# A change to a kernel

A Trainium2 kernel in raw Bass. Each change is traced through the code before it is run; then its result is given, and at the end why.

## The inputs

From the reference program:

~~~python
D_MODEL = 1024
BATCH = 1
SEQ = 256
DEPTH = 1
D_RNN = D_MODEL
RNN_HEADS = 8
RNN_BLOCK = D_RNN // RNN_HEADS
RNN_CONV = 4
RG_C = 8.0
ATT_HEADS = 8
HEAD_DIM = 128
ATT_WIDTH = ATT_HEADS * HEAD_DIM
Q_BLOCK = 128
D_FF = 3 * D_MODEL
FFN_CONV = 3
EPS = 1e-6
IN_SPLITS = (D_RNN, D_RNN, ATT_WIDTH, ATT_WIDTH, ATT_WIDTH, D_MODEL, D_MODEL)
D_IN = sum(IN_SPLITS)
MLA_HEADS = 8
MLA_Q_RANK = 256
MLA_KV_RANK = 128
MLA_NOPE = 64
MLA_ROPE = 32
MLA_V = 64
ROPE_THETA = 10000.0
DSA_HEADS = 8
DSA_KV_HEADS = 2
DSA_HEAD_DIM = 64
IDX_HEADS = 8
IDX_DIM = 32
IDX_TOPK_MAX = 256
N_EXPERTS = 32
TOP_K = 4
D_EXPERT = D_MODEL
SWIGLU_ALPHA = 1.702
SWIGLU_LIMIT = 7.0
NORM_EPS = 1e-6
NEG_INF = -1e30
MOE_BLOCK = 128
MIX_WIDTH = MLA_HEADS * MLA_V + DSA_HEADS * DSA_HEAD_DIM
IN_WIDTH = sum(IN_SPLITS_2)
_drawn_inputs = setup_inputs
def setup_inputs(seed=0):
    out = dict(first_inputs(seed))
    for name, value in second_inputs(seed + 1).items():
        if name != "x":
            out[name + "_2"] = value
    return out
def setup_inputs(seed=0):
    import zlib
    import numpy as np
    out = dict(_drawn_inputs(seed))
    spreads = {}
    factors = {'conv_b': 4.135,
     'rg_ba': 8.0,
     'rg_bx': 8.0,
     'q_norm_g': 5.075,
     'k_norm_g': 5.896,
     'ffn_conv_b': 4.924,
     'b_ada_2': 3.201,
     'g_pre_mix_2': 4.492,
     'g_post_mix_2': 22.261,
     'g_pre_ffn_2': 5.279,
     'g_post_ffn_2': 43.564,
     'g_q_a_2': 8.0,
     'g_kv_a_2': 8.0,
     'b_router_2': 8.0,
     'b_mlp1_2': 37.399,
     'b_mlp2_2': 64.0}
    for name, (base, spread) in spreads.items():
        noise = np.random.default_rng([zlib.crc32(name.encode()), seed]).standard_normal(out[name].shape)
        drawn = base * np.exp(spread * noise) if base else spread * noise
        out[name] = jnp.asarray(drawn.astype(out[name].dtype))
    for name, factor in factors.items():
        out[name] = (out[name] * factor).astype(out[name].dtype)
    return out
~~~

## The kernel

This version passes the check below. Parts that the changes do not touch are left out, as marked.

~~~python
from contextlib import ExitStack
import numpy as np
import concourse.bass as bass
from concourse import mybir
F32 = mybir.dt.float32
BF16 = mybir.dt.bfloat16
I32 = mybir.dt.int32
ALU = mybir.AluOpType
ACT = mybir.ActivationFunctionType
AX = mybir.AxisListType
S = 256
D = 1024
NK = 8
EPS = 1e-6
NEG = -1e30
NE = 32
CAP = 64
RING = 15
SLOT = 2048
COLS = {}
def _layout_cols():
    n = 0
    for name, w in (("c", 8), ("c2", 8), ("ada_b", 48), ("b_ada2", 48), ("norm1", 8), ("norm2", 8),
                    ("conv_w", 32), ("conv_b", 8), ("ba", 8), ("bx", 8), ("lam", 8), ("qg", 1), ("kg", 1),
                    ("fw", 144), ("fb", 48), ("pre_mix", 8), ("post_mix", 8), ("pre_ffn", 8),
                    ("post_ffn", 8), ("gq", 2), ("gkv", 1)):
        COLS[name] = (n, w)
        n += w
    return n
NCOL = _layout_cols()
CONST = {}
def _layout_consts():
    n = 0
    for name, w in (("ident", 128), ("ones", 128), ("nones", 128), ("negU", 128), ("uinc", 128), ("smask", 384),
                    ("sbias", 384), ("cbias", 384), ("iota", 256), ("freq", 1), ("sign", 1)):
        CONST[name] = (n, w)
        n += w
    return n
NCONST = _layout_consts()
def constants():
    c = np.zeros((128, NCONST), np.float32)
    def put(name, v):
        o, w = CONST[name]
        c[:, o:o + w] = v
# ... lines 45 to 60 left out
    fr = np.float32(10000.0) ** (-np.arange(half, dtype=np.float32) / np.float32(half))
# ... lines 62 to 64 left out
def two_pi_parts():
    rest = 2.0 * np.pi
    parts = []
    for _ in range(4):
        e = np.floor(np.log2(rest))
        q = 2.0 ** (e - 11)
        v = np.floor(rest / q) * q
        parts.append(float(v))
        rest -= v
    return parts
class Prog:
    ENGINES = ("pe", "act", "dve", "pool", "sp")
    def __init__(self, me, eng, semaphore):
        self.me, self.eng, self.semaphore = me, eng, semaphore
        self.new_semaphores("")
    def new_semaphores(self, suffix):
        self.sem = {e: self.semaphore("s_" + e + suffix) for e in self.ENGINES}
        self.restart()
    def restart(self):
        self.cnt = {e: 0 for e in self.ENGINES}
        self.seen = {}
    def wait(self, eng, *tokens):
        if eng != self.me:
            return
        for t in _flat(tokens):
            sem, val = (self.sem[t[0]], t[1]) if isinstance(t[0], str) else t
            if self.seen.get(id(sem), 0) < val:
                self.seen[id(sem)] = val
                self.eng.wait_ge(sem, val)
    def op(self, eng, fn, *tokens, inc=True):
        self.wait(eng, *tokens)
        if inc:
            self.cnt[eng] += 1
        if eng == self.me:
            made = fn(self.eng)
            if inc:
                made.then_inc(self.sem[eng], 1)
        return (eng, self.cnt[eng]) if inc else None
    def dma(self, eng, fn, sem, *tokens):
        self.wait(eng, *tokens)
        if eng == self.me:
            fn(self.eng).then_inc(sem, 16)
    def last(self, eng):
        return (eng, self.cnt[eng]) if self.cnt[eng] else None
    def begin_if(self, engines, load, limit):
        self.before, self.saw = dict(self.cnt), dict(self.seen)
        self.branch = ExitStack()
        if self.me in engines:
            self.branch.enter_context(self.eng.If(load(self.eng) > limit))
    def end_if(self, engines):
        self.branch.close()
        self.seen = self.saw
        if self.me in engines:
            with self.eng.Else():
                self.eng.wait_ge(self.sem[self.me], self.before[self.me])
                self.eng.sem_inc(self.sem[self.me], self.cnt[self.me] - self.before[self.me])
    def begin_loop(self, engines, load):
        self.restart()
        self.rounds = ExitStack()
        if self.me in engines:
            self.rounds.enter_context(self.eng.While(lambda: load(self.eng) > 0))
    def end_loop(self, load, clear, bar, go, again):
        if self.me == "sp":
            self.eng.wait_ge(bar, len(go))
            for s in clear:
                self.eng.sem_clear(s)
            self.eng.sem_clear(bar)
            with self.eng.If(load(self.eng) > 0):
                for dst, src, sem in again:
                    self.eng.dma_start(dst, src).then_inc(sem, 16)
            for s in go.values():
                self.eng.sem_inc(s, 1)
        elif self.me in go:
            self.eng.wait_ge(self.sem[self.me], self.cnt[self.me])
            self.eng.sem_inc(bar, 1)
            self.eng.wait_ge(go[self.me], 1)
            self.eng.sem_clear(go[self.me])
        self.rounds.close()
        self.restart()
def _flat(x):
    for t in x:
        if t is None:
            continue
        if isinstance(t, tuple):
            yield t
        else:
            yield from _flat(t)
def program(nc, a, out, stage=99):
    with ExitStack() as ctx:
        made = {}
        def sb(name, shape, dt=F32):
            if name not in made:
                made[name] = ctx.enter_context(nc.sbuf_tensor(name, shape, dt))
            return made[name]
        def psum(name):
            if name not in made:
                made[name] = ctx.enter_context(nc.psum_tensor(name, [128, 512], F32))
            return made[name]
        def sem(name):
            if name not in made:
                made[name] = ctx.enter_context(nc.semaphore(name))
            return made[name]
# ... lines 167 to 173 left out
def walk(me, eng, a, out, sb, psum, sem):
        P = Prog(me, eng, sem)
        serial = [False]
        def V(fn, *w):
            return P.op("dve", fn, P.last("dve") if serial[0] else None, *w)
        def A(fn, *w):
            return P.op("act", fn, *w)
        def G(fn, *w):
            return P.op("pool", fn, *w)
        def T(fn, *w, inc=False):
            return P.op("pe", fn, *w, inc=inc)
        ring = sb("ring", [128, RING, SLOT])
# ... lines 186 to 190 left out
        hT = sb("hT", [128, 8, 256])
        SCN = 14700
        scr = sb("scr", [128, SCN])
        B = [psum(f"bank{i}") for i in range(8)]
        def K(name, a0=0, a1=None):
            o, w = CONST[name]
            return con[:, o + a0:o + (w if a1 is None else a1)]
        def C(name, i=0, n=1):
            o, w = COLS[name]
            return col[:, o + i:o + i + n]
        used = [0]
        def carve(*dims):
            n = int(np.prod(dims))
            o = used[0]
            used[0] += n
            assert used[0] <= SCN, used[0]
            v = scr[:, o:o + n]
            if len(dims) == 2:
                v = v.rearrange("p (a b) -> p a b", a=dims[0])
            if len(dims) == 3:
                v = v.rearrange("p (a b c) -> p a b c", a=dims[0], b=dims[1])
            return v
        def fence():
            every = [P.last(e) for e in ("pe", "act", "dve", "pool")]
            for e in ("pe", "act", "dve", "pool"):
                P.wait(e, *every)
            used[0] = 0
        freed = {i: None for i in range(8)}
        turn = [0]
        pool_banks = [list(range(8))]
        def bank():
            lst = pool_banks[0]
            i = lst[turn[0] % len(lst)]
            turn[0] += 1
            return i, B[i], freed[i]
# ... lines 226 to 229 left out
        def slot_view(s, src, n):
            dst = ring[0:src.shape[0], s, 0:n]
            if len(src.shape) == 3:
                dst = dst.rearrange("p (a b) -> p a b", a=src.shape[1])
            return dst
        def load(src, n=SLOT):
            s = piece[0] % RING
            piece[0] += 1
            assert slot_free[s] is not False
            slot_use[s] += 16
            dst = slot_view(s, src, n)
            P.dma("sp", lambda e: e.dma_start(dst, src), slot_sem[s], slot_free[s])
            slot_free[s] = False
            return s, ring[:, s, 0:n], (slot_sem[s], slot_use[s])
        def done(s, token):
            slot_free[s] = token
        s_small = [sem(f"small{i}") for i in range(8)]
# ... lines 247 to 255 left out
        def rms(src, n, dim, sq, rst, width, *w):
            flat = src.rearrange("p a b -> p (a b)") if n > 1 else src
            sqf = sq.rearrange("p a b -> p (a b)") if n > 1 else sq
            t = A(lambda e: e.activation(sqf, flat, ACT.Square), *w)
            i, b, fr = bank()
            for k in range(n):
                rk = sq[:, k, :] if n > 1 else sq
                tt = T(lambda e, k=k, rk=rk: e.matmul(b[:, 0:width], K("ones"), rk, start=(k == 0), stop=(k == n - 1)),
                       t, fr, t_con, inc=(k == n - 1))
            t = A(lambda e: e.activation(rst, b[:, 0:width], ACT.Sqrt, bias=eps[:, 0:1], scale=1.0 / dim), tt, t_eps)
            freed[i] = t
            return V(lambda e: e.reciprocal(rst, rst), t)
# ... lines 268 to 270 left out
        def make_crep(src, *w):
            v = None
            for k in range(8):
                v = V(lambda e, k=k: e.tensor_scalar(crep[:, k, :], K("ones", 0, 32), src[:, k:k + 1], None, ALU.mult),
                      t_con, t_col, P.last("pe"), *w)
            return v
# ... lines 277 to 315 left out
        def tiles2(v, rhs, w, kn=8, b=None, fr=None):
            for j in range(2):
                for k in range(kn):
                    t = T(lambda e, j=j, k=k: e.matmul(b[:, 256 * j:256 * j + 256],
                                                       v[:, k * 256 + j * 128:k * 256 + j * 128 + 128],
                                                       rhs[:, k, :], start=(k == 0), stop=(k == kn - 1)),
                          fr, w, inc=(j == 1 and k == kn - 1))
            return t
# ... lines 324 to 336 left out
        def w_in(ci):
            s, v, tl = load(a["w_in"][ci])
            return s, v, tl
        def t_tile_chunk(ci):
            s, v, tl = w_in(ci)
            i, b, fr = bank()
            t = tiles2(v, hT, [tl, t_h], b=b, fr=fr)
            done(s, t)
            return i, b, t
# ... lines 346 to 409 left out
        def att2(h):
            i, b, t1 = att[h]
            w0, w1 = Wt[8][:, 0:384], Wt[9][:, 0:384]
            T(lambda e: e.matmul(b[:, 0:384], K("negU"), w1, start=False, stop=False, skip_group_check=True), t1)
            t = T(lambda e: e.matmul(b[:, 128:256], K("nones"), w1[:, 256:384], start=False, stop=True,
                                     skip_group_check=True), inc=True)
            t1 = V(lambda e: e.tensor_tensor(w0, b[:, 0:384], K("sbias"), ALU.add), t, P.last("act"))
            freed[i] = t1
            t1 = A(lambda e: e.activation(w0, w0, ACT.Exp), t1)
            att[h] = t1
        def att3(h):
            w0 = Wt[8][:, 0:384]
            i, b, fr = bank()
            T(lambda e: e.matmul(b[:, 0:256], vv[:, 0, h * 128:(h + 1) * 128], w0[:, 0:256], start=True, stop=False,
                                 skip_group_check=True), fr, att[h], t_v)
            t = T(lambda e: e.matmul(b[:, 128:256], vv[:, 1, h * 128:(h + 1) * 128], w0[:, 256:384], start=False,
                                     stop=True, skip_group_check=True), inc=True)
            t1 = V(lambda e: e.tensor_copy(qk[0][:, h, :], b[:, 0:256]), t)
            freed[i] = t1
            att[h] = t1
        def step(n):
            if n % 2 == 0:
                if n >= 2:
                    att3(n // 2 - 1)
                if n < 16:
                    att1(n // 2)
            else:
                att2(n // 2)
        def mixv(c):
            return mix[:, 2 * c:2 * c + 2, :].rearrange("p a b -> p (a b)")
# ... lines 440 to 527 left out
        t_m2 = ada(a["ada_w"], 2, 0, "ada_b", t_c)
        def project_add(w, src, t_src, blk, gate, scale=None):
            o = []
            for c in range(4):
# ... lines 532 to 541 left out
            return o
        P.wait("dve", t_m1, t_m2)
        t_x1 = project_add(a["w_out"], mix, [t_mix[c] for c in range(4)], 0, 16)
        fence()
# ... lines 546 to 614 left out
        cs = carve(256)
        dist, isc, selb = carve(384), carve(384), carve(384)
        W = [carve(512) for _ in range(6)]
# ... lines 618 to 632 left out
        t1 = V(lambda e: e.tensor_single_scalar(pci[:, 0, :], posc, 12, ALU.arith_shift_right), (s_p[1], 16))
        t1 = V(lambda e: e.tensor_single_scalar(pci[:, 1, :], posc, 4095, ALU.bitwise_and), t1)
        t = V(lambda e: e.tensor_copy(phi, pi[:, 0, :]), t)
        t = V(lambda e: e.tensor_copy(plo, pi[:, 1, :]), t)
        t1 = V(lambda e: e.tensor_copy(pcf[:, :, :], pci[:, :, :]), t1)
        for tt, o0, w in ((0, 0, 128), (1, 128, 256)):
# ... lines 639 to 644 left out
            t_dist = A(lambda e: e.activation(d, d, ACT.Abs), t2)
            P.wait("dve", t_dist)
        ang, r1, r2 = W[2][:, 0:256], W[2][:, 256:512], W[3][:, 0:256]
        r3 = W[3][:, 256:512]
        TP = two_pi_parts()
        t = V(lambda e: e.scalar_tensor_tensor(ang, phi, 4096.0, plo, ALU.mult, ALU.add), t)
        t = V(lambda e: e.tensor_scalar(ang, ang, K("freq"), None, ALU.mult), t, t_con)
        for _ in range(2):
# ... lines 653 to 666 left out
        t1 = V(lambda e: e.memset(halfpi[:, :], np.pi / 2))
        t2 = A(lambda e: e.activation(r1[64:96, :], ang[64:96, :], ACT.Abs), t)
        t2 = A(lambda e: e.activation(cs[64:96, :], r1[64:96, :], ACT.Sin, scale=-1.0, bias=halfpi[64:96, 0:1]),
               t2, t1)
        t3 = A(lambda e: e.activation(cs[96:128, :], ang[96:128, :], ACT.Sin), t)
        t_cs = V(lambda e: e.tensor_scalar(cs[96:128, :], cs[96:128, :], K("sign")[96:128, :], None, ALU.mult), t3)
        t_cs = [t_cs, t2]
        def chunk2(n):
            s, v, tl = load(a["w2in"][n])
            i, b, fr = bank()
            t = tiles2(v, hT, [tl, t_h], b=b, fr=fr)
            done(s, t)
            return i, b, t
        i, b, t = chunk2(4)
        t_qi = A(lambda e: e.activation(qi.rearrange("p a b -> p (a b)"), b[:, :], ACT.Copy), t)
        freed[i] = t_qi
        i, b, t = chunk2(5)
        t1 = A(lambda e: e.activation(ki, b[:, 0:256], ACT.Copy), t)
        t_ki = A(lambda e: e.activation(kd, b[:, 256:512], ACT.Copy), t)
        freed[i] = t_ki
        s, v, tl = load(a["wv"], 8 * 136)
        i, b, fr = bank()
        for tt in range(2):
# ... lines 690 to 697 left out
        freed[i] = t_w
# ... lines 699 to 717 left out
        def topk():
            for lo, hi in ((0, 128), (128, 384)):
                sv = isc[:, lo:hi]
                t = t_is
                for _ in range(8):
                    t = V(lambda e: e.max(m8, sv), t)
                    t = V(lambda e: e.match_replace(sv, m8, sv, -3e38), t)
            t = V(lambda e: e.tensor_scalar(selb, isc, -2e38, NEG, ALU.is_gt, ALU.mult), t)
            return V(lambda e: e.tensor_tensor(selb, selb, K("cbias"), ALU.add), t)
# ... lines 727 to 729 left out
        t1 = V(lambda e: e.tensor_copy(cqf, b[:, :]), t)
        freed[i] = t1
        t2 = rms(cq, 2, 256, W[0].rearrange("p (a b) -> p a b", a=2), W[1][:, 0:256], 256, t1)
# ... lines 733 to 736 left out
        t1 = V(lambda e: e.tensor_copy(ckv, b[:, 0:256]), t)
        t2 = V(lambda e: e.tensor_tensor(W[5][64:96, 0:256], b[64:96, 256:512], cs[64:96, :], ALU.mult), t, t_cs)
        t3 = V(lambda e: e.tensor_tensor(W[5][64:96, 256:512], b[96:128, 256:512], cs[96:128, :], ALU.mult), t)
        freed[i] = t3
        t3 = V(lambda e: e.tensor_tensor(W[5][64:96, 0:256], W[5][64:96, 0:256], W[5][64:96, 256:512], ALU.add),
               t2, t3)
        t_kr = V(lambda e: e.tensor_copy(kh[64:96, :, :],
                                         W[5][64:96, 0:256].unsqueeze(1).to_broadcast([32, 8, 256])), t3)
        t2 = rms(ckv, 1, 128, W[0][:, 0:256], W[1][:, 0:256], 256, t1, t_cq)
# ... lines 746 to 751 left out
        s, v, tl = load(a["qb"])
# ... lines 753 to 773 left out
        s, v, tl = load(a["kvb"], 1024)
# ... lines 775 to 783 left out
        for tt in range(2):
# ... lines 785 to 866 left out
        for c in range(4):
            s, v, tl = load(a["w_o"][c])
            i, b, fr = bank()
            t = tiles2(v, mix2, [tl, t_mx], b=b, fr=fr)
            done(s, t)
            t_mo = V(lambda e: e.tensor_copy(mo[:, 2 * c:2 * c + 2, :].rearrange("p a b -> p (a b)"), b[:, :]), t)
            freed[i] = t_mo
        t_r = rms(mo, 8, D, sq, W[0][:, 0:256], 256, t_mo, P.last("pe"))
        t1 = V(lambda e: e.tensor_tensor(mc[:, 8:16], modc[:, 1, 16:24], C("post_mix", 0, 8), ALU.mult))
        t2 = V(lambda e: e.tensor_tensor(mo, mo, W[0][:, 0:256].unsqueeze(1).to_broadcast([128, 8, 256]), ALU.mult),
# ... lines 877 to 885 left out
        fence()
        h4 = carve(2, 1024)
        acc = carve(2, 1024)
        lg, mk, gt, posm = carve(2, 32), carve(2, 32), carve(2, 32), carve(2, 32)
        tmp = [carve(2, 32) for _ in range(3)]
        sm = carve(32)
        mm8 = carve(2, 8)
        zer = carve(32)
        cntf = carve(32)
        gT = carve(2, 128)
        xe = [carve(512) for _ in range(3)]
        selT = [carve(256) for _ in range(3)]
        sel = [carve(2, 64) for _ in range(2)]
        selg = [carve(2, 128) for _ in range(2)]
        w0, w1, w2, aT, ysb = [carve(512) for _ in range(5)]
        b1h = carve(1024)[0:96].bitcast(BF16)
        sel96 = carve(1024)[0:96].bitcast(BF16)
        cnti = sb("cnti", [128, 33], I32)
        s_wr, v, tl = load(a["wr"], 256)
        i, b, fr = bank()
        for tt in range(2):
            for k in range(8):
                t = T(lambda e: e.matmul(b[:, 32 * tt:32 * tt + 32], hT[:, k, tt * 128:(tt + 1) * 128],
                                         v[:, k * 32:(k + 1) * 32], start=(k == 0), stop=(k == 7)),
                      fr, tl, inc=(tt == 1 and k == 7))
        done(s_wr, t)
        brt = sb("brt", [128, 32])
        P.dma("sp", lambda e: e.dma_start(brt[:, :], a["br"]), s_p[2])
# ... lines 914 to 916 left out
        freed[i] = t_lg
        t_z = V(lambda e: e.memset(zer, 0.0))
        t_g = []
        for tt in range(2):
            l = lg[:, tt, :]
# ... lines 922 to 925 left out
            t1 = V(lambda e: e.tensor_scalar(gtt, l, v4, 0.0, ALU.is_gt, ALU.add, accum_out=so[:, 0:1]), t)
            t2 = V(lambda e: e.tensor_scalar(eq, l, v4, None, ALU.is_equal), t)
            t2 = V(lambda e: e.tensor_tensor_scan(cum, eq, zer, 0.0, ALU.add, ALU.add), t2, t_z)
            t1 = V(lambda e: e.tensor_scalar(so[:, 1:2], so[:, 0:1], -1.0, 4.0, ALU.mult, ALU.add), t1)
# ... lines 930 to 937 left out
        i, b, fr = bank()
# ... lines 939 to 943 left out
        t1 = V(lambda e: e.tensor_tensor(posm, b[:, 0:64].rearrange("p (a b) -> p a b", a=2), mk, ALU.mult), t)
        t2 = V(lambda e: e.tensor_copy(cntf, b[:, 64:96]), t)
        freed[i] = t2
        t_pos = V(lambda e: e.tensor_scalar(posm, posm, -1.0, None, ALU.add), t1)
        t_ci = V(lambda e: e.tensor_copy(cnti[:, 0:32], cntf), t2)
        t_ci = V(lambda e: e.tensor_reduce(cnti[:, 32:33], cntf, AX.X, ALU.max), t2)
        for tt in range(2):
# ... lines 951 to 958 left out
        s_b2, vb2, tl = load(a["b2"], 1024)
        i, b, fr = bank()
        for tt in range(2):
# ... lines 962 to 964 left out
        freed[i] = t
        t_acc = []
        for tt in range(2):
            for q in range(2):
                i, b, fr = bank()
                t1 = T(lambda e: e.matmul(b[:, :], gT[0:32, tt, :], vb2[0:32, q * 512:(q + 1) * 512], start=True,
                                          stop=True), fr, tl, t, inc=True)
                t_acc.append(V(lambda e: e.tensor_copy(acc[:, tt, q * 512:(q + 1) * 512], b[:, :]), t1))
                freed[i] = t_acc[-1]
        done(s_b2, t1)
        s_b1, vb1, tl = load(a["b1"], 2048)
        t = tl
        for q in range(4):
            src = vb1[0:96, q * 512:(q + 1) * 512]
            fb, ff_ = w0[0:96, :], w1[0:96, :]
            hb16 = w2[0:96, 0:256].bitcast(BF16)
            dst = b1h[:, q * 512:(q + 1) * 512]
            t = V(lambda e: e.tensor_copy(hb16, src), t)
            t = V(lambda e: e.tensor_copy(dst[0:32], hb16[0:32]), t)
# ... lines 984 to 989 left out
            t = V(lambda e: e.tensor_copy(dst[64:96], ff_[64:96]), t)
        t_b1 = t
        done(s_b1, t)
        s_s, vs, tl = load(a["sel96"])
        t_s96 = V(lambda e: e.tensor_copy(sel96, vs[0:96, :]), tl)
        done(s_s, t_s96)
        fence_tokens = [P.last(e) for e in ("pe", "act", "dve")]
        for e_ in ("pe", "act", "dve"):
            P.wait(e_, fence_tokens, [freed[n] for n in range(8)])
        P.wait("sp", t_ci)
        for e_ in ("pe", "act", "dve"):
            P.wait(e_, t_ci, t_b1, t_s96, t_pos, t_g)
        serial[0] = False
        pool_banks[0] = [2, 3]
        hid = [B[0], B[1]]
        OUT = [[B[4], B[5]], [B[6], B[7]]]
        xe_free, selT_free, sel_free = [None] * 3, [None] * 3, [None] * 2
        hid_free, act_free, aT_free, y_free, w_free = [[None] for _ in range(5)]
        gathered = {}
        def gather(x, c):
            buf = 2 if c else x % 2
            i2 = c
            io = K("iota", 128 * c, 128 * c + 128)
            for tt in range(2):
                t1 = V(lambda e: e.tensor_scalar(sel[i2][:, tt, :], io[:, 0:64], posm[:, tt, x:x + 1], None,
                                                 ALU.is_equal), sel_free[i2], t_pos)
                t2 = V(lambda e: e.tensor_scalar(selg[i2][:, tt, :], io, posm[:, tt, x:x + 1], gt[:, tt, x:x + 1],
                                                 ALU.is_equal, ALU.mult), sel_free[i2], t_g)
            i, b, fr = bank()
            for k in range(8):
                for tt in range(2):
                    t = T(lambda e: e.matmul(b[:, 64 * k:64 * k + 64], h4[:, tt, k * 128:(k + 1) * 128],
                                             sel[i2][:, tt, :], start=(tt == 0), stop=(tt == 1)), fr, t1, t_h4,
                          inc=(k == 7 and tt == 1))
            t1 = A(lambda e: e.activation(xe[buf], b[:, :], ACT.Copy), t, xe_free[buf])
            freed[i] = t1
            i, b, fr = bank()
            for tt in range(2):
                t = T(lambda e: e.transpose(b[:, 128 * tt:128 * tt + 128], selg[i2][:, tt, :], K("ident")), fr, t2,
                      inc=(tt == 1))
            sel_free[i2] = t
            t2 = A(lambda e: e.activation(selT[buf], b[:, 0:256], ACT.Copy), t, selT_free[buf])
            freed[i] = t2
            gathered[x, c] = (t1, t2)
        def up(x, c, pieces_):
            buf = 2 if c else x % 2
            for n in range(2):
                for hf in range(2):
                    o0 = hf * 1024 + n * 512
                    T(lambda e: e.matmul(hid[n][64 * hf:64 * hf + 64, :], sel96[:, x * 64:(x + 1) * 64],
                                         b1h[:, o0:o0 + 512], start=True, stop=False, skip_group_check=True),
                      hid_free[0], t_b1, t_s96)
            for k in range(8):
                s, v, tl = pieces_[k]
                for n in range(2):
                    for hf in range(2):
                        o0 = hf * 1024 + n * 512
                        t = T(lambda e: e.matmul(hid[n][64 * hf:64 * hf + 64, :], xe[buf][:, k * 64:(k + 1) * 64],
                                                 v[:, o0:o0 + 512], start=False, stop=(k == 7),
                                                 skip_group_check=True),
                              tl, gathered[x, c][0], inc=(k == 7 and n == 1 and hf == 1))
            xe_free[buf] = t
            ts = []
            for n in range(2):
                hv = hid[n][:, :].rearrange("p (f two) -> p f two", two=2)
                sl = slice(256 * n, 256 * n + 256)
                tg = V(lambda e: e.tensor_scalar(w0[:, sl], hv[:, :, 0], 7.0, None, ALU.min), t, act_free[0])
                tl2 = V(lambda e: e.tensor_scalar(w1[:, sl], hv[:, :, 1], -7.0, 7.0, ALU.max, ALU.min), t)
                hid_free[0] = tl2
                tsg = A(lambda e: e.activation(w2[:, sl], w0[:, sl], ACT.Sigmoid, scale=1.702), tg, w_free[0])
                t3 = V(lambda e: e.scalar_tensor_tensor(w1[:, sl], w1[:, sl], 1.0, w0[:, sl], ALU.add, ALU.mult),
                       tg, tl2)
                ts.append(V(lambda e: e.tensor_tensor(w0[:, sl], w1[:, sl], w2[:, sl], ALU.mult), t3, tsg))
            w_free[0] = ts[-1]
            return ts
        first = [True]
        def down(x, c, ts, pieces_):
            buf = 2 if c else x % 2
            i, b, fr = bank()
            for q in range(4):
                t = T(lambda e: e.transpose(b[:, 128 * q:128 * q + 128], w0[:, 128 * q:128 * q + 128], K("ident")),
                      fr, ts[q // 2], inc=(q == 3))
            act_free[0] = t
            t = A(lambda e: e.activation(aT, b[:, :], ACT.Copy), t, aT_free[0])
            freed[i] = t
            i, b, fr = bank()
            for kt in range(8):
                s, v, tl = pieces_[kt // 2]
                q, hf = kt % 4, kt // 4
                for oh in range(2):
                    t1 = T(lambda e: e.matmul(b[64 * oh:64 * oh + 64, :],
                                              aT[:, 128 * q + 64 * hf:128 * q + 64 * hf + 64],
                                              v[:, (kt % 2) * 1024 + oh * 512:(kt % 2) * 1024 + oh * 512 + 512],
                                              start=(kt == 0), stop=(kt == 7), skip_group_check=True), fr, t, tl,
                           inc=(kt == 7 and oh == 1))
            aT_free[0] = t1
            t1 = A(lambda e: e.activation(ysb, b[:, :], ACT.Copy), t1, y_free[0])
            freed[i] = t1
            new = first[0]
            for tt in range(2):
                for oh in range(2):
                    t = T(lambda e: e.matmul(OUT[tt][oh][:, :], selT[buf][64 * oh:64 * oh + 64,
                                                                         tt * 128:(tt + 1) * 128],
                                             ysb[64 * oh:64 * oh + 64, :], start=new, stop=False,
                                             skip_group_check=True), t1, gathered[x, c][1],
                          inc=(tt == 1 and oh == 1))
            y_free[0] = t
            selT_free[buf] = t
            first[0] = False
        w1_v = a["w_mlp1"].rearrange("x (k p) n -> x k p n", p=128)
        w2_v = a["w_mlp2"].rearrange("x (m k p) n -> x m p k n", p=128, k=2)
        plan = []
        for x in range(NE):
            plan += [(w1_v[x, k], 1) for k in range(8)] + [(w2_v[x, m], 2) for m in range(4)]
        phase_sems = [sem(f"wl{n}") for n in range(RING)]
        slot_sem[:] = phase_sems
        slot_use[:] = [0] * RING
        again = []
        ahead = []
        for src, _ in plan[:RING]:
            s = piece[0] % RING
            ahead.append(load(src))
            again.append((slot_view(s, src, SLOT), src, phase_sems[s]))
        P.new_semaphores("_l")
        engines = ("pe", "act", "dve", "sp")
        def rest(e):
            return e.value_load(cnti[0:1, 32:33], min_val=-1000, max_val=256)
        P.begin_loop(engines, rest)
        t_pos = t_g = t_h4 = t_b1 = None
        t_s96 = []
        for n in range(8):
            freed[n] = None
        nload = [RING]
        def next_pieces(n):
            o = []
            while len(queue) < n:
                queue.append(load(plan[nload[0]][0]))
                nload[0] += 1
            for _ in range(n):
                o.append(queue.pop(0))
            return o
        queue = list(ahead)
        for s, _, _ in ahead:
            slot_free[s] = False
        gather(0, 0)
        for x in range(NE):
            p1 = next_pieces(8)
            p2 = next_pieces(4)
            ts = up(x, 0, p1)
            if x + 1 < NE:
                gather(x + 1, 0)
            down(x, 0, ts, p2)
            P.begin_if(("pe", "act", "dve"), lambda e: e.value_load(cnti[0:1, x:x + 1], min_val=-1000, max_val=256),
                       CAP)
            gather(x, 1)
            ts = up(x, 1, p1)
            down(x, 1, ts, p2)
            P.end_if(("pe", "act", "dve"))
            for s, _, _ in p1 + p2:
                done(s, P.last("pe"))
        serial[0] = True
        for tt in range(2):
            for q in range(2):
                V(lambda e: e.tensor_tensor(acc[:, tt, q * 512:(q + 1) * 512], OUT[tt][q][:, :],
                                            acc[:, tt, q * 512:(q + 1) * 512], ALU.add), P.last("pe"))
        P.wait("dve", P.last("act"), P.last("pe"))
        V(lambda e: e.tensor_scalar(posm, posm, -2.0 * CAP, None, ALU.add))
        V(lambda e: e.tensor_scalar(cntf, cntf, -2.0 * CAP, None, ALU.add))
        V(lambda e: e.tensor_copy(cnti[:, 0:32], cntf))
        V(lambda e: e.tensor_reduce(cnti[:, 32:33], cntf, AX.X, ALU.max))
        clear = [P.sem[e] for e in ("pe", "act", "dve")] + phase_sems
        go = {e: sem("go_" + e) for e in ("pe", "act", "dve")}
        P.end_loop(rest, clear, sem("bar"), go, again)
        ss = sm
        t_f = []
        for tt in range(2):
            t = A(lambda e: e.activation(h4[:, tt, :], acc[:, tt, :], ACT.Square, accum_out=ss[:, tt:tt + 1]))
            t = A(lambda e: e.activation(ss[:, 2 + tt:3 + tt], ss[:, tt:tt + 1], ACT.Sqrt, bias=eps[:, 0:1],
                                         scale=1.0 / D), t)
            t = V(lambda e: e.reciprocal(ss[:, 4 + tt:5 + tt], ss[:, 2 + tt:3 + tt]), t)
            t_f.append(V(lambda e: e.tensor_scalar(acc[:, tt, :], acc[:, tt, :], ss[:, 4 + tt:5 + tt], None,
                                                   ALU.mult), t))
        pool_banks[0] = list(range(8))
        for n in (4, 5, 6, 7):
            freed[n] = t_f
        for n in (0, 1, 2, 3):
            freed[n] = None
        t_c1 = V(lambda e: e.tensor_tensor(mc[:, 0:8], modc[:, 1, 40:48], C("post_ffn", 0, 8), ALU.mult))
        s_out = sem("s_out")
        for c in range(4):
            i, b, fr = bank()
# ... lines 1181 to 1192 left out
    def np_(n):
        return np.asarray(i[n])
    def cols(n):
        return np_(n).reshape(-1, 128).T
    def pieces(w, width=256):
        k, n = w.shape
        return np.ascontiguousarray(w.reshape(k // 128, 128, n // width, width).transpose(2, 1, 0, 3)).reshape(
            n // width, 128, k // 128 * width)
# ... lines 1201 to 1213 left out
    up = np_("ffn_up")[0].reshape(8, 128, 2, 24, 128)
# ... lines 1215 to 1242 left out
def kernel(**inputs):
# ... lines 1244 to 1247 left out
    for name, v in lay_out(inputs).items():
        arrays["in_" + name] = v
        aps[name] = nc.dram_tensor("in_" + name, v.shape, mybir.dt.from_np(v.dtype), kind="ExternalInput").ap()
    o = nc.dram_tensor("out_xT", (128, 8, 256), F32, kind="ExternalOutput").ap()
# ... lines 1252 to 1256 left out
~~~

## The check

Each version is built for the chip and then run in the instruction-level simulator with its race detector on. The run must end, and the outputs must be finite and agree with the reference within bounds. A version can fail by a data race, a semaphore race, a deadlock, NaN or inf, wrong values, a read of memory that it has not written, or a refusal by the build. The simulator fills memory that was never written with NaN and refuses most reads of bytes that still belong to an earlier tile. The race detector takes semaphore waits and drains, with what follows from them, as order. Queue order serves between TensorE's matmuls and transposes, except in the row-tile case below; on another engine it does not order a compute instruction's write after an earlier compute instruction's read, whatever the distance. It also counts as data races, when nothing orders them, two engines on one PSUM bank and 32-partition quadrant, reads included; two matmuls from different row tiles of one tiling mode into one bank and quadrant; and two Pool instructions in which different Q7 cores both read or both write the same 16 partitions, the cores being counted from each operand's start partition. A wait on an engine's compute instruction covers its earlier compute instructions. Most reads of SBUF or PSUM bytes last written under another tensor's name are refused, padding included.

## Change 1, to the kernel above

~~~diff
--- before.py
+++ after.py
@@ -106,18 +106,27 @@
             fn(self.eng).then_inc(sem, 16)
     def last(self, eng):
         return (eng, self.cnt[eng]) if self.cnt[eng] else None
-    def begin_if(self, engines, load, limit):
-        self.before, self.saw = dict(self.cnt), dict(self.seen)
+    def begin_if(self, engines, taken):
+        self.engines, self.before, self.saw = engines, dict(self.cnt), dict(self.seen)
         self.branch = ExitStack()
         if self.me in engines:
-            self.branch.enter_context(self.eng.If(load(self.eng) > limit))
-    def end_if(self, engines):
+            self.branch.enter_context(self.eng.If(taken))
+        self.full = None
+    def begin_else(self):
         self.branch.close()
-        self.seen = self.saw
-        if self.me in engines:
-            with self.eng.Else():
-                self.eng.wait_ge(self.sem[self.me], self.before[self.me])
-                self.eng.sem_inc(self.sem[self.me], self.cnt[self.me] - self.before[self.me])
+        self.full = self.cnt
+        self.cnt, self.seen = dict(self.before), dict(self.saw)
+        self.branch = ExitStack()
+        if self.me in self.engines:
+            self.branch.enter_context(self.eng.Else())
+    def end_if(self):
+        if self.full is None:
+            self.begin_else()
+        if self.me in self.engines and self.full[self.me] > self.cnt[self.me]:
+            self.eng.wait_ge(self.sem[self.me], self.cnt[self.me])
+            self.eng.sem_inc(self.sem[self.me], self.full[self.me] - self.cnt[self.me])
+        self.branch.close()
+        self.cnt, self.seen = self.full, self.saw
     def begin_loop(self, engines, load):
         self.restart()
         self.rounds = ExitStack()
@@ -893,11 +902,13 @@
         zer = carve(32)
         cntf = carve(32)
         gT = carve(2, 128)
-        xe = [carve(512) for _ in range(3)]
-        selT = [carve(256) for _ in range(3)]
+        xe = [[carve(512), carve(512)] for _ in range(2)]
+        selT = [[carve(256), carve(256)] for _ in range(2)]
+        xg = carve(512)
         sel = [carve(2, 64) for _ in range(2)]
         selg = [carve(2, 128) for _ in range(2)]
-        w0, w1, w2, aT, ysb = [carve(512) for _ in range(5)]
+        w0, w1, w2 = [carve(512) for _ in range(3)]
+        actb = [w0, carve(512)]
         b1h = carve(1024)[0:96].bitcast(BF16)
         sel96 = carve(1024)[0:96].bitcast(BF16)
         cnti = sb("cnti", [128, 33], I32)
@@ -1000,102 +1011,116 @@
         for e_ in ("pe", "act", "dve"):
             P.wait(e_, t_ci, t_b1, t_s96, t_pos, t_g)
         serial[0] = False
-        pool_banks[0] = [2, 3]
-        hid = [B[0], B[1]]
+        HID = [[B[0], B[1]], [B[2], B[3]]]
         OUT = [[B[4], B[5]], [B[6], B[7]]]
-        xe_free, selT_free, sel_free = [None] * 3, [None] * 3, [None] * 2
-        hid_free, act_free, aT_free, y_free, w_free = [[None] for _ in range(5)]
-        gathered = {}
+        spare = hT[:, :, :].rearrange("p a b -> p (a b)")
+        aT = [spare[:, 0:512], spare[:, 512:1024]]
+        ysb = [spare[:, 1024:1536], spare[:, 1536:2048]]
+        tok = {}
         def gather(x, c):
-            buf = 2 if c else x % 2
-            i2 = c
             io = K("iota", 128 * c, 128 * c + 128)
+            xb, sb_ = xe[c][x % 2], selT[c][x % 2]
             for tt in range(2):
-                t1 = V(lambda e: e.tensor_scalar(sel[i2][:, tt, :], io[:, 0:64], posm[:, tt, x:x + 1], None,
-                                                 ALU.is_equal), sel_free[i2], t_pos)
-                t2 = V(lambda e: e.tensor_scalar(selg[i2][:, tt, :], io, posm[:, tt, x:x + 1], gt[:, tt, x:x + 1],
-                                                 ALU.is_equal, ALU.mult), sel_free[i2], t_g)
-            i, b, fr = bank()
-            for k in range(8):
-                for tt in range(2):
-                    t = T(lambda e: e.matmul(b[:, 64 * k:64 * k + 64], h4[:, tt, k * 128:(k + 1) * 128],
-                                             sel[i2][:, tt, :], start=(tt == 0), stop=(tt == 1)), fr, t1, t_h4,
-                          inc=(k == 7 and tt == 1))
-            t1 = A(lambda e: e.activation(xe[buf], b[:, :], ACT.Copy), t, xe_free[buf])
-            freed[i] = t1
-            i, b, fr = bank()
+                t_s = V(lambda e: e.tensor_scalar(sel[c][:, tt, :], io[:, 0:64], posm[:, tt, x:x + 1], None,
+                                                  ALU.is_equal), tok.get(("sel", c)))
             for tt in range(2):
-                t = T(lambda e: e.transpose(b[:, 128 * tt:128 * tt + 128], selg[i2][:, tt, :], K("ident")), fr, t2,
-                      inc=(tt == 1))
-            sel_free[i2] = t
-            t2 = A(lambda e: e.activation(selT[buf], b[:, 0:256], ACT.Copy), t, selT_free[buf])
-            freed[i] = t2
-            gathered[x, c] = (t1, t2)
-        def up(x, c, pieces_):
-            buf = 2 if c else x % 2
-            for n in range(2):
+                t_sg = V(lambda e: e.tensor_scalar(selg[c][:, tt, :], io, posm[:, tt, x:x + 1],
+                                                   gt[:, tt, x:x + 1], ALU.is_equal, ALU.mult), tok.get(("selg", c)))
+            for tt in range(2):
                 for hf in range(2):
-                    o0 = hf * 1024 + n * 512
-                    T(lambda e: e.matmul(hid[n][64 * hf:64 * hf + 64, :], sel96[:, x * 64:(x + 1) * 64],
-                                         b1h[:, o0:o0 + 512], start=True, stop=False, skip_group_check=True),
-                      hid_free[0], t_b1, t_s96)
-            for k in range(8):
-                s, v, tl = pieces_[k]
+                    t = T(lambda e: e.matmul(B[3][64 * hf:64 * hf + 64, :], sel[c][:, tt, :],
+                                             h4[:, tt, hf * 512:(hf + 1) * 512], start=(tt == 0), stop=(tt == 1),
+                                             skip_group_check=True), t_s, freed[3], inc=(tt == 1 and hf == 1))
+            tok["sel", c] = t
+            t_xg = A(lambda e: e.activation(xg, B[3][:, :], ACT.Copy), t, tok.get("xg"))
+            for tt in range(2):
+                t = T(lambda e: e.transpose(B[2][:, 128 * tt:128 * tt + 128], selg[c][:, tt, :], K("ident")), t_sg,
+                      freed[2], inc=(tt == 1))
+            tok["selg", c] = t
+            t_sT = V(lambda e: e.tensor_copy(sb_, B[2][:, 0:256]), t, tok.get(("selT", c, x % 2)))
+            freed[2] = t_sT
+            for q in range(4):
+                t = T(lambda e: e.transpose(B[3][:, 128 * q:128 * q + 128], xg[:, 128 * q:128 * q + 128],
+                                            K("ident")), t_xg, inc=(q == 3))
+            tok["xg"] = t
+            t_xe = A(lambda e: e.activation(xb, B[3][:, :], ACT.Copy), t, tok.get(("xe", c, x % 2)))
+            freed[3] = t_xe
+            tok["gathered", c, x] = (t_xe, t_sT)
+        def up(x, cs, pieces_):
+            for c in cs:
                 for n in range(2):
                     for hf in range(2):
                         o0 = hf * 1024 + n * 512
-                        t = T(lambda e: e.matmul(hid[n][64 * hf:64 * hf + 64, :], xe[buf][:, k * 64:(k + 1) * 64],
-                                                 v[:, o0:o0 + 512], start=False, stop=(k == 7),
-                                                 skip_group_check=True),
-                              tl, gathered[x, c][0], inc=(k == 7 and n == 1 and hf == 1))
-            xe_free[buf] = t
+                        T(lambda e: e.matmul(HID[c][n][64 * hf:64 * hf + 64, :], sel96[:, x * 64:(x + 1) * 64],
+                                             b1h[:, o0:o0 + 512], start=True, stop=False, skip_group_check=True),
+                          [freed[0], freed[1]] if c == 0 else [freed[2], freed[3]])
+            o = []
+            for k in range(8):
+                s, v, tl = pieces_[k]
+                xo = 128 * (k % 4) + 64 * (k // 4)
+                for c in cs:
+                    for n in range(2):
+                        for hf in range(2):
+                            o0 = hf * 1024 + n * 512
+                            t = T(lambda e: e.matmul(HID[c][n][64 * hf:64 * hf + 64, :],
+                                                     xe[c][x % 2][:, xo:xo + 64], v[:, o0:o0 + 512], start=False,
+                                                     stop=(k == 7), skip_group_check=True),
+                                  tl, tok["gathered", c, x][0], inc=(c == cs[-1] and n == 1 and hf == 1))
+                o.append(t)
+            return o
+        def act(c, t):
             ts = []
             for n in range(2):
-                hv = hid[n][:, :].rearrange("p (f two) -> p f two", two=2)
+                hv = HID[c][n][:, :].rearrange("p (f two) -> p f two", two=2)
                 sl = slice(256 * n, 256 * n + 256)
-                tg = V(lambda e: e.tensor_scalar(w0[:, sl], hv[:, :, 0], 7.0, None, ALU.min), t, act_free[0])
+                tg = V(lambda e: e.tensor_scalar(actb[c][:, sl], hv[:, :, 0], 7.0, None, ALU.min), t,
+                       tok.get(("actb", c)), tok.get("w"))
                 tl2 = V(lambda e: e.tensor_scalar(w1[:, sl], hv[:, :, 1], -7.0, 7.0, ALU.max, ALU.min), t)
-                hid_free[0] = tl2
-                tsg = A(lambda e: e.activation(w2[:, sl], w0[:, sl], ACT.Sigmoid, scale=1.702), tg, w_free[0])
-                t3 = V(lambda e: e.scalar_tensor_tensor(w1[:, sl], w1[:, sl], 1.0, w0[:, sl], ALU.add, ALU.mult),
-                       tg, tl2)
-                ts.append(V(lambda e: e.tensor_tensor(w0[:, sl], w1[:, sl], w2[:, sl], ALU.mult), t3, tsg))
-            w_free[0] = ts[-1]
-            return ts
-        first = [True]
-        def down(x, c, ts, pieces_):
-            buf = 2 if c else x % 2
-            i, b, fr = bank()
+                tsg = A(lambda e: e.activation(w2[:, sl], actb[c][:, sl], ACT.Sigmoid, scale=1.702), tg, tok.get("w"))
+                t3 = V(lambda e: e.scalar_tensor_tensor(w1[:, sl], w1[:, sl], 1.0, actb[c][:, sl], ALU.add,
+                                                        ALU.mult), tg, tl2)
+                freed[2 * c + n] = tl2
+                ts.append((sl, t3, tsg))
+            o = [V(lambda e: e.tensor_tensor(actb[c][:, sl], w1[:, sl], w2[:, sl], ALU.mult), t3, tsg)
+                 for sl, t3, tsg in ts]
+            tok["w"] = o
+            return o
+        def turn_act(c, ts):
             for q in range(4):
-                t = T(lambda e: e.transpose(b[:, 128 * q:128 * q + 128], w0[:, 128 * q:128 * q + 128], K("ident")),
-                      fr, ts[q // 2], inc=(q == 3))
-            act_free[0] = t
-            t = A(lambda e: e.activation(aT, b[:, :], ACT.Copy), t, aT_free[0])
-            freed[i] = t
-            i, b, fr = bank()
+                t = T(lambda e: e.transpose(B[2 + c][:, 128 * q:128 * q + 128], actb[c][:, 128 * q:128 * q + 128],
+                                            K("ident")), freed[2 + c], ts[q // 2], inc=(q == 3))
+            tok["actb", c] = t
+            t = A(lambda e: e.activation(aT[c], B[2 + c][:, :], ACT.Copy), t, tok.get(("aT", c)))
+            freed[2 + c] = t
+            return t
+        def down(x, cs, ta, pieces_, new):
+            o = []
             for kt in range(8):
                 s, v, tl = pieces_[kt // 2]
                 q, hf = kt % 4, kt // 4
-                for oh in range(2):
-                    t1 = T(lambda e: e.matmul(b[64 * oh:64 * oh + 64, :],
-                                              aT[:, 128 * q + 64 * hf:128 * q + 64 * hf + 64],
-                                              v[:, (kt % 2) * 1024 + oh * 512:(kt % 2) * 1024 + oh * 512 + 512],
-                                              start=(kt == 0), stop=(kt == 7), skip_group_check=True), fr, t, tl,
-                           inc=(kt == 7 and oh == 1))
-            aT_free[0] = t1
-            t1 = A(lambda e: e.activation(ysb, b[:, :], ACT.Copy), t1, y_free[0])
-            freed[i] = t1
-            new = first[0]
-            for tt in range(2):
-                for oh in range(2):
-                    t = T(lambda e: e.matmul(OUT[tt][oh][:, :], selT[buf][64 * oh:64 * oh + 64,
-                                                                         tt * 128:(tt + 1) * 128],
-                                             ysb[64 * oh:64 * oh + 64, :], start=new, stop=False,
-                                             skip_group_check=True), t1, gathered[x, c][1],
-                          inc=(tt == 1 and oh == 1))
-            y_free[0] = t
-            selT_free[buf] = t
-            first[0] = False
+                for c in cs:
+                    for oh in range(2):
+                        t = T(lambda e: e.matmul(B[2 + c][64 * oh:64 * oh + 64, :],
+                                                 aT[c][:, 128 * q + 64 * hf:128 * q + 64 * hf + 64],
+                                                 v[:, (kt % 2) * 1024 + oh * 512:(kt % 2) * 1024 + oh * 512 + 512],
+                                                 start=(kt == 0), stop=(kt == 7), skip_group_check=True), ta[c], tl,
+                              inc=(kt % 2 == 1 and c == cs[-1] and oh == 1))
+                if kt % 2:
+                    o.append(t)
+            for c in cs:
+                tok["aT", c] = t
+                ty = A(lambda e: e.activation(ysb[c], B[2 + c][:, :], ACT.Copy), o[-1], tok.get(("y", c)))
+                freed[2 + c] = ty
+                for tt in range(2):
+                    for oh in range(2):
+                        t = T(lambda e: e.matmul(OUT[tt][oh][:, :],
+                                                 selT[c][x % 2][64 * oh:64 * oh + 64, tt * 128:(tt + 1) * 128],
+                                                 ysb[c][64 * oh:64 * oh + 64, :], start=(new and c == 0), stop=False,
+                                                 skip_group_check=True), ty, tok["gathered", c, x][1],
+                              inc=(tt == 1 and oh == 1))
+                tok["y", c] = t
+                tok["selT", c, x % 2] = t
+            return o
         w1_v = a["w_mlp1"].rearrange("x (k p) n -> x k p n", p=128)
         w2_v = a["w_mlp2"].rearrange("x (m k p) n -> x m p k n", p=128, k=2)
         plan = []
@@ -1115,8 +1140,6 @@
         def rest(e):
             return e.value_load(cnti[0:1, 32:33], min_val=-1000, max_val=256)
         P.begin_loop(engines, rest)
-        t_pos = t_g = t_h4 = t_b1 = None
-        t_s96 = []
         for n in range(8):
             freed[n] = None
         nload = [RING]
@@ -1131,22 +1154,50 @@
         queue = list(ahead)
         for s, _, _ in ahead:
             slot_free[s] = False
-        gather(0, 0)
+        many = {}
+        def lists(x):
+            gather(x, 0)
+            n = {}
+            for me_ in ("pe", "act", "dve"):
+                if P.me == me_:
+                    n[me_] = P.eng.value_load(cnti[0:1, x:x + 1], min_val=-1000, max_val=256) > CAP
+            many[x] = n.get(P.me)
+            P.begin_if(("pe", "act", "dve"), many[x])
+            gather(x, 1)
+            P.end_if()
+        lists(0)
         for x in range(NE):
+            if x + 1 < NE:
+                lists(x + 1)
             p1 = next_pieces(8)
+            P.begin_if(("pe",), many[x])
+            tk = up(x, (0, 1), p1)
+            P.begin_else()
+            up(x, (0,), p1)
+            P.end_if()
+            for (s, _, _), t in zip(p1, tk):
+                done(s, t)
+            tok["xe", 0, x % 2] = tok["xe", 1, x % 2] = tk[-1]
+            ta = {}
+            ts = act(0, tk[-1])
+            P.begin_if(("act", "dve", "pe"), many[x])
+            t1_ = act(1, tk[-1])
+            ta[1] = turn_act(1, t1_)
+            P.end_if()
+            freed[2] = [freed[2], P.last("dve")]
+            ta[0] = turn_act(0, ts)
             p2 = next_pieces(4)
-            ts = up(x, 0, p1)
-            if x + 1 < NE:
-                gather(x + 1, 0)
-            down(x, 0, ts, p2)
-            P.begin_if(("pe", "act", "dve"), lambda e: e.value_load(cnti[0:1, x:x + 1], min_val=-1000, max_val=256),
-                       CAP)
-            gather(x, 1)
-            ts = up(x, 1, p1)
-            down(x, 1, ts, p2)
-            P.end_if(("pe", "act", "dve"))
-            for s, _, _ in p1 + p2:
-                done(s, P.last("pe"))
+            P.begin_if(("pe", "act"), many[x])
+            td = down(x, (0, 1), ta, p2, x == 0)
+            P.begin_else()
+            down(x, (0,), ta, p2, x == 0)
+            P.end_if()
+            for (s, _, _), t in zip(p2, td):
+                done(s, t)
+            for n in (2, 3):
+                freed[n] = P.last("act")
+            for c in (0, 1):
+                tok["y", c] = tok["selT", c, x % 2] = tok["aT", c] = P.last("pe")
         serial[0] = True
         for tt in range(2):
             for q in range(2):
~~~

### Trace

1. The hunks in order.
- `begin_if`/`begin_else`/`end_if`: an If with a real Else. `cnt` and `seen` are restored for the Else, and the shorter Else is padded with increments.
- Carves: `xe` and `selT` become 2x2, `xg` is new, `actb` has two buffers, `aT` and `ysb` leave `scr`.
- Body: `HID` uses banks 0-3 and `OUT` banks 4-7. `aT` and `ysb` lie in `hT`. Dictionary `tok` holds tokens. `gather`, `up`, `act`, `turn_act` and `down` are rewritten.
- The removed `t_pos = ... = None` lines go with the removed names in the waits.
- Loop: `lists(x)`, `many[x]`, and branches around `up`, `act(1)` and `down`.

2. Space in `scr`, in floats. h4, acc 4096; lg, mk, gt, posm 256; tmp 192; sm, mm8, zer, cntf 112; gT 256: 4912. xe 2048, selT 1024, xg 512: 8496. sel 256, selg 512: 9264. w0-w2 and the second `actb` 2048: 11312. b1h, sel96 2048: 13360. That is under `SCN = 14700`.

3. Does writing `aT` and `ysb` into `hT` meet a late reader? The last printed reads of `hT` are the router matmuls on PE. Before the loop, `P.wait(e_, fence_tokens, ...)` makes ACT wait for PE's last count, which covers them. ACT writes all 512 columns of each view before PE reads them. Closed.

4. `gather(x, c)`. Each of `B[3]`'s two 64-partition halves gets two accumulating matmuls, tt=0 with start and tt=1 without, in quadrants 0-1 and 2-3. The Trainium skill's PSUM page makes the zero region a bank times the quadrants written, so one half does not clear the other. ACT copies to `xg`, the transposes back into `B[3]` wait `t_xg`, and `xe` is copied after them. Piece k sits at `128 * (k % 4) + 64 * (k // 4)`: k=0 at 0, k=3 at 384, k=4 at 64, k=7 at 448. Half hf holds columns hf*512 onward on partitions 64*hf, so transposing block q gives k=q in columns 0-63 and k=q+4 in columns 64-127. The indices agree.

5. Buffers in `gather`. DVE rewrites `sel[c]` after `tok["sel", c]` and `selg[c]` after `tok["selg", c]`; `xg` waits for the PE transposes through `tok["xg"]`. Bank 3 waits `freed[3]` and bank 2 waits `freed[2]`. When the branch of `lists` is skipped, the Else first waits for each engine's own count and then adds the difference, so a token of the full count still implies that engine's earlier work. No gap here.

6. Branch around `up`. In the If, `inc=(c == cs[-1] and n == 1 and hf == 1)` gives one increment per k, 8 in all. The Else, with `cs=(0,)`, also gives 8. The padding is 0, and `tk` from the If is valid in both. `up` writes nothing into `tok`, and its Else reads `tok["gathered", 0, x]`, made by the unconditional `gather(x, 0)`. This one balances.

7. `act(0)`, then `act(1)` in a branch. DVE's write of `w1` for c=1 could follow the c=0 product that reads `w1`. The preceding `tg` waits `tok.get("w")`, which is c=0's two products, and ACT's `w2` write waits it too. `turn_act(1)` into bank 3 waits `freed[3]`, the second DVE read. `turn_act(0)` into bank 2 waits `P.last("dve")`. No conflict.

8. Ring, 15 slots. x=0 pops 12 of the 15 ahead. x=1 needs 8, so 5 loads go to the slots of the first five pieces of `ahead`, released by `tk[0..4]`. Its p2 loads the slots of the next four, released by `tk[5..7]` and `td[0]`. Middle trips repeat this distance and the last stops with the plan. The assertion in `load` holds.

9. Branch around `down`, counts. Let PE's count before it be p and ACT's be a. If, `cs=(0, 1)`: the eight `kt` steps give p+1 to p+4 (odd `kt`). Then c=0: the ACT copy makes a+1 and the OUT matmuls make p+5. Then c=1: a+2 and p+6. Else, `cs=(0,)`: p+1 to p+4, a+1, p+5, then padding of 1 on PE and 1 on ACT. Totals agree and `td` holds p+1 to p+4 in both.

10. Do tokens leak between the two traces? `begin_else` restores `self.cnt` and `self.seen`, but `tok` is a Python dictionary of `walk` that nothing restores. The If trace ends c=0 with
`tok["y", c] = t`
so `tok["y", 0] = ("pe", p+5)`. The Else trace then calls `down(x, (0,), ...)` and evaluates
`ty = A(lambda e: e.activation(ysb[c], ...), o[-1], tok.get(("y", c)))`
with `o[-1] = ("pe", p+4)` and `tok["y", 0] = ("pe", p+5)`. Python evaluates that argument at this call, after the If trace has overwritten it.

11. Is this wait emitted? ACT's restored `seen` comes from before the branch, where nothing above p had been waited for on PE's semaphore. `P.wait` sees less than p+5 and emits `wait_ge(sem[pe], p+5)` in ACT's Else.

12. Can PE reach p+5 in the Else? Its fifth increment hangs on the last OUT matmul, `inc=(tt == 1 and oh == 1)`, and every OUT matmul waits `ty = ("act", a+1)`. That increment belongs to the ACT copy waiting for p+5. PE's padding `sem_inc` comes after those matmuls in PE's stream. No other instruction raises either semaphore. ACT waits for PE's p+5 while PE waits for ACT's a+1: a closed cycle.

13. Does the Else run? The condition is `cnti[x] > CAP` with CAP 64. There are 256 tokens with 4 choices each, 1024 assignments over 32 experts. All 32 above 64 would need more than 2048, so some expert takes the Else on the first round, whatever the router biases. At the first such x the cycle is met.

14. Could the simulator refuse something sooner? `many[x]` is a comparison built once from a `value_load` and used in up to four Ifs; `cnti` is not rewritten until the end of the round, after `P.last("pe")` and `P.last("act")` are waited for. Whether the builder keeps that register alive is not shown. `OUT` starts with `new and c == 0`, first at x=0 in either branch, once per bank. Each OUT bank receives one row tile per oh, since `OUT[tt][oh]` pairs oh with its own bank. Nothing printed fails earlier.

15. Weighing. The cycle in step 12 is certain on every schedule at the first expert with at most 64 tokens. No race, space fault or uninitialised read was found before it. The forecast is a hang inside the expert loop.

Verdict before the run: it deadlocks (chance of passing: 3 in 100).

### Result

The version deadlocked.

~~~text
DeadlockException: Deadlock detected!
simulate(): machine quiescent with 23 timeline(s) still parked — deadlock:
  Core 0: ACT waits for PE, PE waits for ACT.
  The program has branches, so an instruction said to be still to come may never run.
  Core 0: ACT is stuck at I-12558 (Activation, kernel.py:1112): s_pe_l (Sem151) is 26 and must be >= 27. PE I-3253 (Matmult, kernel.py:1031) adds 1 on each pass of its loop, and PE is stuck in that loop at I-3555; 1219 more instructions would add to it.
  Core 0: PE is stuck at I-3555 (Matmult, kernel.py:1116): s_act_l (Sem152) is 14 and must be >= 15. ACT I-12487 (Activation, kernel.py:1035) adds 1 on each pass of its loop, and ACT is stuck in that loop at I-12558; 515 more instructions would add to it.
  Core 0: PL is stuck at I-18035 (EventSemaphore): barrier_Pool_Activation_PE_DVE_SP_gather (Sem96) is 0 and mu
~~~

## Trying a fix

Steps 10 to 12 found it: ACT at 1112 wants `s_pe_l` 27 (p+5, now 26), PE at 1116 wants `s_act_l` 15 (a+1, now 14). The Else needs the pre-branch `tok["y", 0]`; dropping the write in `down` supplies that, since the loop sets it afterwards.

~~~diff
--- before.py
+++ after.py
@@ -1119,5 +1119,4 @@
                                                  skip_group_check=True), ty, tok["gathered", c, x][1],
                               inc=(tt == 1 and oh == 1))
-                tok["y", c] = t
                 tok["selT", c, x % 2] = t
             return o
~~~

Both traces of `down` now read the `tok["y", c]` of the previous expert, set to `P.last("pe")` after `P.end_if()`, so no wait names a later increment. Each call uses each `ysb[c]` once and needs no newer token. `tok["aT", c]` and `tok["selT", c, x % 2]` are not read by `down`; counts stay equal. The remaining risk is a fault behind the hang, such as a left-out late reader of `hT`, and it weighs little. Chance of passing: 87 in 100.

The patched version passed the check.

The run confirms that the hang is gone and that no fault stood behind it in the simulator; the patched version was not run on a chip. The patch cures the fault and adds no wait. The forecast's "the previous expert" does not fit x=0, where `tok.get(("y", c))` is None. The writes of `tok["aT", c]` and `tok["selT", c, x % 2]` in `down` are likewise replaced after the branch.

## Why change 1 failed

The rule comes from the code: a token made in one branch names an increment that, in the other branch, may stand behind the waiter. Before the change the Else traced no operation, only padding, so it read no token of the If. A chip would hang too: the Trainium skill's hang-debugging page names an unsatisfiable set of semaphore waits as a cause.

The trace in hindsight. The forecast was right. Step 10 decided it, with steps 11 and 12 closing the cycle. PE's count before `down` at x=0 is 22 (four gathers at 3, `up` 8, two `turn_act` calls) and ACT's is 14, so the stop is at x=0 and the first expert already took the Else; step 13 had argued only that some expert must. Step 12's "No other instruction raises either semaphore" is too wide: the message counts 1219 more instructions that would add to PE's semaphore and 515 to ACT's, but each stands behind the stuck instruction in its own engine's stream, so the cycle stays closed. Step 14's doubt, whether `many[x]` stays usable across four Ifs, is settled for the build and simulator by the patched version, which keeps it. Step 3 rested on printed reads of `hT`, with some lines left out; the passing run met no conflict there.

To carry over. When both arms of a branch are traced in turn by one Python program, check the tables of wait tokens as well as the counters: an entry that the If stored and a wait in the Else reads must name a count that the Else reaches without that waiter. A token stored in the If can otherwise make the Else wait on an increment that stands behind its own waiter.
